# Reordered attention-output matmuls on the tensor engine, with a new head layout for `w_out` and `mixT` and a swap of two PSUM bank assignments

A Trainium2 kernel in raw Bass, reviewed for correctness before it was run.

## The reference

~~~python
import jax, jax.numpy as jnp
from jax import lax
import numpy as np
D_MODEL = 1024
BATCH = 1
SEQ = 2048
DEPTH = 1
CHUNK = 64
EPS = 1e-6
GLA_HEADS = 4
GLA_DK = 64
GLA_DV = 128
GLA_LOWRANK = 16
GLA_GATE_NORM = 16.0
GLA_QK = GLA_HEADS * GLA_DK
GLA_V = GLA_HEADS * GLA_DV
SWA_HEADS = 8
SWA_KV_HEADS = 2
SWA_HD = 64
SWA_WINDOW = 128
SWA_WIN_CHUNKS = max(1, SWA_WINDOW // CHUNK)
SWA_Q = SWA_HEADS * SWA_HD
SWA_KV = SWA_KV_HEADS * SWA_HD
MIX_WIDTH = GLA_V + SWA_Q
IN_SPLITS = (GLA_QK, GLA_QK, GLA_V, GLA_V, GLA_LOWRANK, SWA_Q, SWA_KV, SWA_KV)
IN_WIDTH = 2 * GLA_QK + 2 * GLA_V + GLA_LOWRANK + SWA_Q + 2 * SWA_KV
N_GROUPS = 4
EXP_PER_GROUP = 8
N_EXPERTS = N_GROUPS * EXP_PER_GROUP
TOP_K = 2
D_FF_EXPERT = 512
MOE_BLOCK = 256
kernel_name = "hymba_gla_swa_sink_hmoe_block"
def rms_norm(x, w):
    xf = x.astype(jnp.float32)
    y = xf * lax.rsqrt(jnp.mean(xf * xf, axis=-1, keepdims=True) + EPS)
    return (y * w.astype(jnp.float32)).astype(x.dtype)
def gla_chunked(q, k, v, log_a):
    B, S, H, dk = q.shape
    nC = S // CHUNK
    f32 = jnp.float32
    def to_chunks(t):
        return t.reshape(B, nC, CHUNK, H, t.shape[-1]).transpose(0, 3, 1, 2, 4).astype(f32)
    qc = to_chunks(q) * (dk ** -0.5)
    kc = to_chunks(k)
    vc = to_chunks(v)
    b = jnp.cumsum(to_chunks(log_a), axis=3)
    b_last = b[:, :, :, -1:]
    q_dec = qc * jnp.exp(b)
    k_inv = kc * jnp.exp(-b)
    k_end = kc * jnp.exp(b_last - b)
    causal = jnp.tril(jnp.ones((CHUNK, CHUNK), dtype=bool))
    att = jnp.einsum('bhnik,bhnjk->bhnij', q_dec, k_inv)
    att = jnp.where(causal, att, 0.0)
    o_intra = jnp.einsum('bhnij,bhnjv->bhniv', att, vc)
    d_state = jnp.einsum('bhnjk,bhnjv->bhnkv', k_end, vc)
    decay = jnp.exp(b_last[:, :, :, 0])
    def step(state, inp):
        dec, ds = inp
        return dec[..., None] * state + ds, state
    s0 = jnp.zeros((B, H, dk, vc.shape[-1]), f32)
    _, s_in = lax.scan(step, s0, (jnp.moveaxis(decay, 2, 0), jnp.moveaxis(d_state, 2, 0)))
    s_in = jnp.moveaxis(s_in, 0, 2)
    o_inter = jnp.einsum('bhnik,bhnkv->bhniv', q_dec, s_in)
    o = o_intra + o_inter
    return o.transpose(0, 2, 3, 1, 4).reshape(B, S, H, vc.shape[-1])
def swa_sink_alibi(q, k, v, sinks):
    B, S, Hq, d = q.shape
    Hkv = k.shape[2]
    R = Hq // Hkv
    nC = S // CHUNK
    W = SWA_WIN_CHUNKS
    qc = q.reshape(B, nC, CHUNK, Hkv, R, d)
    def band(t):
        tc = t.reshape(B, nC, CHUNK, Hkv, d)
        tp = jnp.pad(tc, ((0, 0), (W - 1, 0), (0, 0), (0, 0), (0, 0)))
        return jnp.concatenate([tp[:, w:w + nC] for w in range(W)], axis=2)
    kb = band(k)
    vb = band(v)
    s = jnp.einsum('bnigrd,bnjgd->bngrij', qc, kb, preferred_element_type=jnp.float32) * (d ** -0.5)
    i = jnp.arange(CHUNK)[:, None]
    j = jnp.arange(W * CHUNK)[None, :]
    dist = jnp.abs(i + (W - 1) * CHUNK - j).astype(jnp.float32)
    slopes = (2.0 ** (-8.0 * (jnp.arange(Hq, dtype=jnp.float32) + 1.0) / Hq)).reshape(Hkv, R)
    s = s - slopes[:, :, None, None] * dist
    valid = (jnp.arange(nC)[:, None] - (W - 1) + j // CHUNK) >= 0
    s = jnp.where(valid[None, :, None, None, None, :], s, -jnp.inf)
    sink = jnp.broadcast_to(sinks.astype(jnp.float32).reshape(1, 1, Hkv, R, 1, 1), s.shape[:-1] + (1,))
    p = jax.nn.softmax(jnp.concatenate([s, sink], axis=-1), axis=-1)[..., :-1]
    o = jnp.einsum('bngrij,bnjgd->bnigrd', p.astype(v.dtype), vb)
    return o.reshape(B, S, Hq * d)
def token_mixer(u, w_in, b_in, gla_w_a2, gla_b_a2, gla_norm_w, swa_sinks, w_out):
    B, S, _ = u.shape
    z = u @ w_in + b_in
    points = [int(p) for p in np.cumsum(IN_SPLITS)[:-1]]
    q_a, k_a, v_a, g_a, lr_a, q_b, k_b, v_b = jnp.split(z, points, axis=-1)
    log_a = jax.nn.log_sigmoid((lr_a @ gla_w_a2 + gla_b_a2).astype(jnp.float32)) / GLA_GATE_NORM
    o_a = gla_chunked(q_a.reshape(B, S, GLA_HEADS, GLA_DK), k_a.reshape(B, S, GLA_HEADS, GLA_DK),
                      v_a.reshape(B, S, GLA_HEADS, GLA_DV), log_a.reshape(B, S, GLA_HEADS, GLA_DK))
    o_a = o_a * lax.rsqrt(jnp.mean(o_a * o_a, axis=-1, keepdims=True) + EPS) * gla_norm_w.astype(jnp.float32)
    o_a = (o_a * jax.nn.silu(g_a.reshape(B, S, GLA_HEADS, GLA_DV).astype(jnp.float32)))
    o_a = o_a.reshape(B, S, GLA_V).astype(u.dtype)
    o_b = swa_sink_alibi(q_b.reshape(B, S, SWA_HEADS, SWA_HD), k_b.reshape(B, S, SWA_KV_HEADS, SWA_HD),
                         v_b.reshape(B, S, SWA_KV_HEADS, SWA_HD), swa_sinks).astype(u.dtype)
    return jnp.concatenate([o_a, o_b], axis=-1) @ w_out
def hier_moe(u, w_group, b_group, w_router, b_router, w_gate, w_up, w_down):
    B, S, D = u.shape
    T = B * S
    A = T * TOP_K
    hf = u.reshape(T, D)
    gp = jax.nn.softmax((hf @ w_group).astype(jnp.float32) + b_group.astype(jnp.float32), axis=-1)
    g_w, g_idx = lax.top_k(gp, 1)
    el = ((hf @ w_router).astype(jnp.float32) + b_router.astype(jnp.float32)).reshape(T, N_GROUPS, EXP_PER_GROUP)
    el = jnp.take_along_axis(el, g_idx[:, :, None], axis=1)[:, 0]
    e_val, e_idx = lax.top_k(el, TOP_K)
    gate = jax.nn.softmax(e_val, axis=-1) * g_w
    eid = (g_idx * EXP_PER_GROUP + e_idx).reshape(A)
    order = jnp.argsort(eid)
    eid_s = eid[order]
    tok_s = order // TOP_K
    gate_s = gate.reshape(A)[order]
    sizes = jnp.bincount(eid, length=N_EXPERTS)
    start = jnp.cumsum(sizes) - sizes
    psizes = (sizes + MOE_BLOCK - 1) // MOE_BLOCK * MOE_BLOCK
    pend = jnp.cumsum(psizes)
    pstart = pend - psizes
    dest = pstart[eid_s] + jnp.arange(A) - start[eid_s]
    n_blocks = -(-A // MOE_BLOCK) + N_EXPERTS
    x_pad = jnp.zeros((n_blocks * MOE_BLOCK, D), hf.dtype).at[dest].set(hf[tok_s])
    blk_e = jnp.minimum(jnp.searchsorted(pend, jnp.arange(n_blocks) * MOE_BLOCK, side='right'), N_EXPERTS - 1)
    def expert_block(args):
        xb, e = args
        return (jax.nn.silu(xb @ w_gate[e]) * (xb @ w_up[e])) @ w_down[e]
    y_pad = lax.map(expert_block, (x_pad.reshape(n_blocks, MOE_BLOCK, D), blk_e)).reshape(-1, D)
    y = y_pad[dest] * gate_s[:, None].astype(y_pad.dtype)
    out = jnp.zeros((T, D), y.dtype).at[tok_s].add(y)
    return out.reshape(B, S, D)
def setup_inputs(seed: int = 0) -> dict:
    key = jax.random.key(seed)
    ks = jax.random.split(key, 20)
    f32 = jnp.float32
    L, D = DEPTH, D_MODEL
    nrm = lambda k, shape, s: jax.random.normal(k, shape, f32) * s
    return {
        "x": jax.random.normal(ks[0], (BATCH, SEQ, D), f32),
        "norm1_w": 1.0 + nrm(ks[1], (L, D), 0.02),
        "w_in": nrm(ks[2], (L, D, IN_WIDTH), D ** -0.5),
        "b_in": nrm(ks[3], (L, IN_WIDTH), 0.01),
        "gla_w_a2": nrm(ks[4], (L, GLA_LOWRANK, GLA_QK), GLA_LOWRANK ** -0.5),
        "gla_b_a2": nrm(ks[5], (L, GLA_QK), 0.1),
        "gla_norm_w": 1.0 + nrm(ks[6], (L, GLA_DV), 0.02),
        "swa_sinks": nrm(ks[7], (L, SWA_HEADS), 0.5),
        "w_out": nrm(ks[8], (L, MIX_WIDTH, D), MIX_WIDTH ** -0.5),
        "norm2_w": 1.0 + nrm(ks[9], (L, D), 0.02),
        "w_group": nrm(ks[10], (L, D, N_GROUPS), D ** -0.5),
        "b_group": nrm(ks[11], (L, N_GROUPS), 0.01),
        "w_router": nrm(ks[12], (L, D, N_EXPERTS), D ** -0.5),
        "b_router": nrm(ks[13], (L, N_EXPERTS), 0.01),
        "w_gate": nrm(ks[14], (L, N_EXPERTS, D, D_FF_EXPERT), D ** -0.5),
        "w_up": nrm(ks[15], (L, N_EXPERTS, D, D_FF_EXPERT), D ** -0.5),
        "w_down": nrm(ks[16], (L, N_EXPERTS, D_FF_EXPERT, D), D_FF_EXPERT ** -0.5),
        "final_norm_w": 1.0 + nrm(ks[17], (D,), 0.02),
    }
def reference(x, norm1_w, w_in, b_in, gla_w_a2, gla_b_a2, gla_norm_w, swa_sinks, w_out, norm2_w,
              w_group, b_group, w_router, b_router, w_gate, w_up, w_down, final_norm_w):
    h = x
    for l in range(DEPTH):
        h = h + token_mixer(rms_norm(h, norm1_w[l]), w_in[l], b_in[l], gla_w_a2[l], gla_b_a2[l],
                            gla_norm_w[l], swa_sinks[l], w_out[l])
        h = h + hier_moe(rms_norm(h, norm2_w[l]), w_group[l], b_group[l], w_router[l], b_router[l],
                         w_gate[l], w_up[l], w_down[l])
    return rms_norm(h, final_norm_w)
_drawn_inputs = setup_inputs
def setup_inputs(seed=0):
    import zlib
    import numpy as np
    out = dict(_drawn_inputs(seed))
    spreads = {}
    factors = {'b_in': 2.802,
     'gla_norm_w': 3.571,
     'swa_sinks': 27.568,
     'b_group': 18.276,
     'b_router': 4.728,
     'final_norm_w': 8.285,
     'norm2_w': 3.578}
    for name, (base, spread) in spreads.items():
        noise = np.random.default_rng([zlib.crc32(name.encode()), seed]).standard_normal(out[name].shape)
        drawn = base * np.exp(spread * noise) if base else spread * noise
        out[name] = __import__('jax').numpy.asarray(drawn.astype(out[name].dtype))
    for name, factor in factors.items():
        out[name] = (out[name] * factor).astype(out[name].dtype)
    return out
~~~

## The kernel before

This version passed the check below.

Parts that the change does not touch are left out, as marked.

~~~python
from contextlib import ExitStack
import concourse.bass as bass
import numpy as np
from concourse import mybir
F32 = mybir.dt.float32
BF16 = mybir.dt.bfloat16
I32 = mybir.dt.int32
ALU = mybir.AluOpType
ACT = mybir.ActivationFunctionType
AX = mybir.AxisListType
P = 128
SEQ, D = 2048, 1024
NT = SEQ // P
KD = D // P
CHUNK = 64
EPS = 1e-6
HA, DK, DV, LOWRANK = 4, 64, 128, 16
HB, HD = 8, 64
WK = P + CHUNK
QKA, VA = HA * DK, HA * DV
NEG = -1.0e30
C_QK, C_V, C_G, C_LR, C_QB = 0, 2 * QKA, 2 * QKA + VA, 2 * QKA + 2 * VA, 2 * QKA + 2 * VA + LOWRANK
C_KB = C_QB + HB * HD
C_VB = C_KB + 2 * HD
IN_W = C_VB + 2 * HD
S_QB, S_KB, S_VB, S_LR = C_LR, C_LR + HB * HD, C_LR + HB * HD + 2 * HD, IN_W - LOWRANK
NG, EPG = 4, 8
NE = NG * EPG
NR = NG + NE
FF = 512
KF = FF // P
CAP = 256
NOV = 16
NSLOT = (NE + NOV) * CAP
TAIL = 32
WIDTHS = (P, P + TAIL // 2, P + TAIL, CAP)
def wait(eng, sem, n):
    if not (isinstance(n, int) and n <= 0):
        eng.wait_ge(sem, n)
def wait_apart(eng, rider, *waits):
    waits = [(sem, n if isinstance(n, int) else eng.compute_val(n)) for sem, n in waits
             if not (isinstance(n, int) and n <= 0)]
    eng.wait_ge(*rider)
    for sem, n in waits:
        eng.wait_ge(sem, n)
CREDIT = 16
class Semaphores:
    def __init__(self, nc, ctx):
        self.made, self.nc, self.ctx = {}, nc, ctx
    def __call__(self, name):
        if name not in self.made:
            self.made[name] = self.ctx.enter_context(self.nc.semaphore(name))
        return self.made[name]
JOBS = [
    ("qk", 0, {"qk_ready": (1, 1)}), ("qdki", 1, {"qdkiT_ready": (1, 1)}),
    ("u2Ta", 2, {"u2T_ready": (2, 1)}), ("u2Tb", 2, {"u2T_ready": (2, 2)}),
    ("att0", 1, {"att_ready": (2, 1)}), ("att1", 1, {"att_ready": (2, 2)}),
    ("dS0", 1, {"Smid_ready": (1, 1)}),
    ("dS1", 1, {"S_ready": (1, 1)}), ("v", 0, {"v_ready": (1, 1)}),
    ("router", 2, {"logits_ready": (1, 1)}),
    ("pTp", 1, {"pT_ready": (3, 1)}), ("pTc0", 1, {"pT_ready": (3, 2)}),
    ("pTc1", 1, {"pT_ready": (3, 3)}), ("g", 0, {"g_ready": (1, 1)}),
    ("og0", 1, {"og_taken": (2, 1)}), ("og1", 1, {"og_taken": (2, 2)}),
    ("ob0", 1, {"ob_taken": (2, 1)}), ("ob1", 1, {"ob_taken": (2, 2)}),
    ("kv", 0, {"kblr_taken": (1, 1), "vb_ready": (1, 1)}), ("mixAT", 1, {"mixAT_taken": (1, 1)}),
    ("la", 0, {"ls_ready": (1, 1)}), ("qb", 0, {"qbT_ready": (1, 1)}),
    ("xTa", -1, {"uT_ready": (2, 1)}), ("xTb", -1, {"uT_ready": (2, 2)}),
    ("wo0", 1, {"h_ready": (2, 1)}), ("wo1", 1, {"h_ready": (2, 2)}),
    ("s0", 0, {"s_taken": (4, 1)}), ("s1", 0, {"s_taken": (4, 2)}),
    ("s2", 0, {"s_taken": (4, 3)}), ("s3", 0, {"s_taken": (4, 4)}),
    ("bb", 0, {"decays_ready": (1, 1)}), ("bl", 0, {"dec_ready": (1, 1)}),
]
INDEX = {name: k for k, (name, _, _) in enumerate(JOBS)}
def mixer(nc, sem, bank, A, C, scratch, ctx):
    def sb(name, shape, dt=F32):
        return ctx.enter_context(nc.sbuf_tensor(name, shape, dt))
    w_in = sb("w_in_sb", [P, KD, IN_W])
    w_out = sb("w_out_sb", [P, KD, D])
    b_tm = sb("b_tm", [P, C_LR + 2 * HD + LOWRANK])
    b_fm = sb("b_fm", [P, 5])
    norm1 = sb("norm1_sb", [P, KD])
    gnorm = sb("gnorm_sb", [P, DV])
    w_a2 = sb("w_a2_sb", [LOWRANK + 1, QKA])
    sinks = sb("sinks_sb", [P, HB])
    w_r = sb("w_r_sb", [P, KD, NR])
    b_r = sb("b_r_sb", [P, NR])
    alibi = sb("alibi", [P, HB, WK])
    cums = sb("cums", [P, 2, P])
    cind = sb("cind", [P, 2])
    causal = sb("causal", [P, P], I32)
    neghalf = sb("neghalf", [P, HA])
    x = sb("x_sb", [P, D])
    h = sb("h_sb", [P, 2, D])
    xn = sb("xn", [P, D])
    v2 = sb("v2_sb", [P, D])
    junk = sb("junk", [P, D], BF16)
    uT = sb("uT", [P, KD, P])
    u2T = sb("u2T", [P, KD, P])
    ss = sb("ss", [P, 16])
    qk = sb("qk_sb", [P, 2 * QKA])
    v = sb("v_sb", [P, 2, VA])
    g = sb("g_sb", [P, VA])
    gm = sb("gm", [P, VA])
# ... lines 104 to 107 left out
    E = sb("decays", [P, 3, QKA])
# ... lines 109 to 114 left out
    S = sb("S", [P, 2, 2, DV])
    Smid = sb("Smid", [P, 2, DV])
    mixA = sb("mixA", [P, VA])
    mixT = sb("mixT", [P, KD, P])
    qbT = sb("qbT", [P, 4, P])
    kb = sb("kb_sb", [P, 2, WK])
    vb = sb("vb_sb", [P, 2, 2 * HD + LOWRANK])
    vlo = sb("vlo", [CHUNK, 2 * HD])
    sc = sb("sc", [P, HB, WK])
    pp = g_t[:, :].rearrange("p (h j) -> p h j", h=HB)
    sm = sb("sm", [P, 6, HB])
    pTp = sb("pTp", [P, 4, P])
    pTc = sb("pTc", [P, HB, P])
    nought = sb("nought", [P, 128])
    ident, norm2, logits = C["ident"], C["norm2"], C["logits"]
    m_, nm, sums, esink, den, rden = (sm[:, n, :] for n in range(6))
    b_tm_vb = b_tm[:, C_LR:C_LR + 2 * HD + LOWRANK]
    def loads(sp):
        sp.dma_start(x[:, :], A["x"][0:P, :]).then_inc(sem("x_loaded"), 16)
        first = [(ident, A["c_ident"]), (norm1[:, :], A["norm1_t"]), (norm2, A["norm2_t"]),
                 (C["tie"][:, :], A["c_tie"]),
                 (neghalf[:, :], A["c_neghalf"])]
        for dst, src in first:
            sp.dma_start(dst, src).then_inc(sem("first_consts"), 16)
        for lo, hi in ((0, C_V), (C_V, C_G), (C_G, C_LR), (C_LR, IN_W)):
            for dst, src, end in ((S_KB, C_KB, IN_W), (S_LR, C_LR, C_QB), (S_QB, C_QB, C_KB)) if lo == C_LR else ((lo, lo, hi),):
                sp.dma_start(w_in[:, :, dst:dst + end - src], A["w_in"][0, :, src:end].rearrange("(k p) n -> p k n", p=P))\
                    .then_inc(sem("w_qb_loaded" if src == C_QB else f"w_in_loaded{lo}"), 16)
            if lo == C_V:
                for dst, src in [(b_tm[:, 0:C_LR], A["b_in"][0:1, 0:C_LR].to_broadcast([P, C_LR])),
                                 (b_tm_vb[:, 0:2 * HD], A["b_in"][0:1, C_VB:IN_W].to_broadcast([P, 2 * HD])),
                                 (b_tm_vb[:, 2 * HD:], A["b_in"][0:1, C_LR:C_QB].to_broadcast([P, LOWRANK])),
                                 (b_fm[:, :], A["b_fm"]), (w_a2[:, :], A["w_a2"]),
                                 (sinks[:, :], A["swa_sinks"].to_broadcast([P, HB])),
                                 (gnorm[:, :], A["gla_norm_w"].to_broadcast([P, DV])),
                                 (cums[:, :, :], A["c_cums"]), (cind[:, :], A["c_cind"]),
                                 (causal[:, :], A["c_causal"]),
                                 (alibi[:, :, :], A["c_alibi"])]:
                    sp.dma_start(dst, src).then_inc(sem("consts"), 16)
                sp.wait_ge(sem("xn_ready"), 1)
                sp.dma_start(x[:, :], A["x"][P:2 * P, :]).then_inc(sem("x_loaded"), 16)
        sp.dma_start(w_out[:, :, :], A["w_out"][0].rearrange("(k p) n -> p k n", p=P)).then_inc(sem("w_out_loaded"), 16)
        sp.dma_start(w_r[:, :, 0:NG], A["w_group"][0].rearrange("(k p) n -> p k n", p=P)).then_inc(sem("w_out_loaded"), 16)
        sp.dma_start(w_r[:, :, NG:NR], A["w_router"][0].rearrange("(k p) n -> p k n", p=P)).then_inc(sem("w_out_loaded"), 16)
        sp.dma_start(b_r[:, 0:NG], A["b_group"].to_broadcast([P, NG])).then_inc(sem("w_out_loaded"), 16)
        sp.dma_start(b_r[:, NG:NR], A["b_router"].to_broadcast([P, NE])).then_inc(sem("w_out_loaded"), 16)
    def clear_y(sp, i):
        blocks = scratch["y"].rearrange("(b p) (r c) -> b p r c", p=P, c=128)
        src = nought[:, None, :].to_broadcast([P, D // 128, 128])
        n = NE // NT
        for m in range(n):
            for b in (2 * (n * i + m) + 1, 2 * NE + n * i + m):
                dst = blocks[b] if isinstance(b, int) else blocks[bass.ds(b, 1)].rearrange("o p r c -> (o p) r c")
                sp.dma_start(dst, src).then_inc(sem("y_cleared"), 16)
    FIRST, CONSTS, W_OUT = 5 * 16, 11 * 16, 5 * 16
    rider = (sem("first_consts"), FIRST)
    def tile_rows(ap, t):
        return ap[t * P:(t + 1) * P, :] if isinstance(t, int) else ap[bass.ds(t * P, P), :]
    def sp_iter(sp, i, par):
        if not isinstance(i, int) or 1 <= i < NT - 1:
            wait_apart(sp, rider, (sem("xn_ready"), i + 1))
            nxt = i + 1 if isinstance(i, int) else (i + 1) & (NT - 1)
            sp.dma_start(x[:, :], tile_rows(A["x"], nxt)).then_inc(sem("x_loaded"), 16)
        if not isinstance(i, int) or i < NT:
            clear_y(sp, i)
            wait_apart(sp, rider, (sem("h_stored"), 16 * (i - 1)),
                       (sem("v2_ready"), i - 1))
            sp.dma_start(h[:, par, :], tile_rows(A["x"], i)).then_inc(sem("xr_loaded"), 16)
        if not isinstance(i, int) or 1 <= i <= NT:
            wait_apart(sp, rider, (sem("h_ready"), 2 * i))
            sp.dma_start(tile_rows(scratch["h"], i - 1), h[:, 1 - par, :]).then_inc(sem("h_stored"), 16)
            wait_apart(sp, rider, (sem("v2_ready"), i))
            sp.dma_start(tile_rows(scratch["v2"], i - 1), v2[:, :]).then_inc(sem("v2_stored"), 16)
    def runs(k, i):
        lag = JOBS[k][1]
        return not isinstance(i, int) or 0 <= i - lag < NT + (lag < 0)
    def bank_free(k, i):
        j, it = k, i
        for _ in range(12):
            j -= 8
            if j < 0:
                j, it = j + len(JOBS), it - 1
            if isinstance(it, int) and it < -1:
                return []
            if runs(j, it):
# ... lines 200 to 202 left out
    def pe_iter(pe, i, par):
        bk = {name: bank[k % 8] for k, (name, _, _) in enumerate(JOBS)}
        def on(name):
            k = INDEX[name]
            if not runs(k, i):
                return False
            for s, n in bank_free(k, i):
                wait(pe, s, n)
            return True
        def transposes(name, src, n):
            for c in range(n):
                m = pe.transpose(bk[name][:, c * P:(c + 1) * P], src(c), ident)
            m.then_inc(sem(name + "_done"), 1)
        def project(name, lo, hi, col=0, stop_inc=True):
            for k in range(KD):
                m = pe.matmul(bk[name][:, col:col + hi - lo], uT[:, k, :], w_in[:, k, lo:hi],
# ... lines 219 to 250 left out
        for a in range(2):
            name = f"att{a}"
            if on(name):
                wait(pe, sem("qdkiT_ready"), i)
                r = slice(64 * a, 64 * a + 64)
                for pr in range(2):
                    m = pe.matmul(bk[name][:, pr * P:(pr + 1) * P], qdkiT[r, 2 + pr, :], qdkiT[r, pr, :],
                                  start=True, stop=True)
                m.then_inc(sem("att_done"), 1)
        for c in range(2):
            name = f"dS{c}"
            if runs(INDEX[name], i):
                wait_apart(pe, rider, *bank_free(INDEX[name], i), (sem("ke_ready"), i))
                r = slice(64 * c, 64 * c + 64)
                for hh in range(HA):
                    a, pr = hh % 2, hh // 2
                    m = pe.matmul(bk[name][64 * a:64 * a + 64, pr * DV:(pr + 1) * DV],
                                  ke[r, hh * DK:(hh + 1) * DK], v[r, 1 - par, hh * DV:(hh + 1) * DV],
                                  start=True, stop=True)
                m.then_inc(sem("dS_done"), 1)
        if on("v"):
            if isinstance(i, int) and i == 0:
                wait(pe, sem(f"w_in_loaded{C_V}"), 16)
            project("v", C_V, C_G).then_inc(sem("v_done"), 1)
        if on("router"):
            if isinstance(i, int):
                wait(pe, sem("w_out_loaded"), W_OUT)
            wait(pe, sem("u2T_ready"), 2 * (i - 2) + 2)
            for k in range(KD):
                m = pe.matmul(bk["router"][:, 0:NR], u2T[:, k, :], w_r[:, k, :], start=k == 0, stop=k == KD - 1)
            m.then_inc(sem("router_done"), 1)
        if on("pTp"):
            wait(pe, sem("p_ready"), 2 * i)
            transposes("pTp", lambda c: pp[:, 2 * c:2 * c + 2, :].rearrange("p h j -> p (h j)"), 4)
        for n in range(2):
            if on(f"pTc{n}"):
                transposes(f"pTc{n}", lambda c: sc[:, 4 * n + c, CHUNK:], 4)
        if on("g"):
            if isinstance(i, int) and i == 0:
                wait(pe, sem(f"w_in_loaded{C_G}"), 16)
            project("g", C_G, C_LR).then_inc(sem("g_done"), 1)
        for a in range(2):
            name = f"og{a}"
            if on(name):
                wait(pe, sem("att_ready"), 2 * (i - 1) + a + 1)
                wait(pe, sem("Smid_ready"), i)
                for pr in range(2):
                    hh = 2 * pr + a
                    o = slice(pr * DV, (pr + 1) * DV)
                    r = slice(64 * a, 64 * a + 64)
                    pe.matmul(bk[name][:, o], attm[:, hh, :], v[:, 1 - par, hh * DV:(hh + 1) * DV],
                              start=True, stop=False, skip_group_check=True)
                    pe.matmul(bk[name][0:64, o], qdkiT[r, pr, 0:64], S[r, 1 - par, pr, :],
                              start=False, stop=True, skip_group_check=True)
                    m = pe.matmul(bk[name][64:128, o], qdkiT[r, pr, 64:128], Smid[r, pr, :],
                                  start=False, stop=True, skip_group_check=True)
                m.then_inc(sem("og_done"), 1)
        for a in range(2):
            name = f"ob{a}"
            if on(name):
                wait(pe, sem("pT_ready"), 3 * i)
                wait(pe, sem("vlo_ready"), i - 1)
                r = slice(64 * a, 64 * a + 64)
                first_tile = isinstance(i, int) and i == 1
                for pr in range(4):
                    hh = 2 * pr + a
                    gg = hh // 4
                    m = pe.matmul(bk[name][r, pr * P:(pr + 1) * P], vb[:, 1 - par, gg * HD:(gg + 1) * HD],
                                  pTc[:, hh, :], start=True, stop=first_tile, skip_group_check=True)
                    if not first_tile:
                        vp = vlo[:, gg * HD:(gg + 1) * HD] if a == 0 else vb[64:128, par, gg * HD:(gg + 1) * HD]
                        m = pe.matmul(bk[name][r, pr * P:(pr + 1) * P], vp, pTp[r, pr, :],
                                      start=False, stop=True, skip_group_check=True)
                m.then_inc(sem("ob_done"), 1)
        if on("kv"):
            if isinstance(i, int) and i == 0:
                wait(pe, sem(f"w_in_loaded{C_LR}"), 2 * 16)
            project_T("kv", S_KB, S_VB, 0)
            project("kv", S_VB, IN_W, col=P).then_inc(sem("kv_done"), 1)
        if on("mixAT"):
            wait(pe, sem("mixA_ready"), i)
            transposes("mixAT", lambda c: mixA[:, c * P:(c + 1) * P], 4)
        if on("qb"):
            if isinstance(i, int) and i == 0:
                wait(pe, sem("w_qb_loaded"), 16)
            for m_ in range(4):
                m = project_T("qb", S_QB + m_ * P, S_QB + (m_ + 1) * P, m_ * P)
                if m_ == 0:
                    on("la")
                    wait(pe, sem("vb_ready"), i + 1)
                    pe.transpose(bk["la"][0:LOWRANK, QKA:QKA + P], vb[:, par, 2 * HD:], ident).then_inc(sem("lrT_done"), 1)
                if m_ == 2:
                    wait(pe, sem("lrT_ready"), i + 1)
                    pe.matmul(bk["la"][:, 0:QKA], lrT[:, :], w_a2[:, :], start=True, stop=True).then_inc(sem("la_done"), 1)
            m.then_inc(sem("qb_done"), 1)
        if (not isinstance(i, int) or i + 1 < NT) and on("xTa"):
            transpose_x(i + 1)
        for n in range(2):
            if on(f"wo{n}"):
                if isinstance(i, int) and i == 1 and n == 0:
                    wait(pe, sem("w_out_loaded"), W_OUT)
                wait(pe, sem("ob_taken"), 2 * i)
                wait(pe, sem("mixAT_taken"), i)
                for k in range(KD):
                    m = pe.matmul(bk[f"wo{n}"][:, :], mixT[:, k, :], w_out[:, k, n * 512:(n + 1) * 512],
                                  start=k == 0, stop=k == KD - 1)
                m.then_inc(sem("wo_done"), 1)
        for n in range(4):
            name, gg, r = f"s{n}", n // 2, slice(64 * (n % 2), 64 * (n % 2) + 64)
            if on(name):
                wait(pe, sem("qbT_ready"), i + 1)
                wait(pe, sem("kb_ready"), i + 1)
                for m_ in range(2):
                    m = pe.matmul(bk[name][:, m_ * WK:(m_ + 1) * WK], qbT[r, 2 * gg + m_, :], kb[r, gg, :], start=True, stop=True)
                m.then_inc(sem("s_done"), 1)
        if on("bb"):
# ... lines 367 to 369 left out
            m.then_inc(sem("bb_done"), 1)
        if on("bl"):
            for pr in range(2):
                m = pe.matmul(bk["bl"][:, 2 * pr:2 * pr + 2], ls[:, pr * P:(pr + 1) * P], cind[:, :],
                              start=True, stop=True)
            m.then_inc(sem("bl_done"), 1)
    BK = {name: bank[k % 8] for k, (name, _, _) in enumerate(JOBS)}
    def act_iter(act, i, par):
        old = not isinstance(i, int) or 1 <= i <= NT
        new = not isinstance(i, int) or i < NT
        def square(t):
            wait(act, sem("x_loaded"), 16 * (t + 1))
            wait(act, sem("ss2_ready"), t - 2)
            act.activation(junk[:, :], x[:, :], ACT.Square, accum_out=ss[:, 0:1]).then_inc(sem("ss1_ready"), 1)
        if isinstance(i, int) and i == 0:
            square(0)
        if old:
            wait(act, sem("qdki_done"), i)
            wait(act, sem("og_done"), 2 * (i - 1))
            act.activation(qdkiT[:, :, :].rearrange("p a b -> p (a b)"), BK["qdki"][:, :], ACT.Copy)\
                .then_inc(sem("qdkiT_ready"), 1)
            for n, (name, dst) in enumerate((("pTp", pTp[:, :, :]), ("pTc0", pTc[:, 0:4, :]), ("pTc1", pTc[:, 4:8, :]))):
                wait(act, sem(name + "_done"), i)
                wait(act, sem("ob_done"), 2 * (i - 1))
                act.activation(dst.rearrange("p a b -> p (a b)"), BK[name][:, :], ACT.Copy).then_inc(sem("pT_ready"), 1)
        if not isinstance(i, int) or i + 1 < NT:
            wait(act, sem("rstd1_ready"), i + 1)
            square(i + 1)
        if old:
            for a in range(2):
                wait(act, sem("og_done"), 2 * (i - 1) + a + 1)
                if a == 0:
                    wait(act, sem("ss1_ready"), min(i + 2, NT) if isinstance(i, int) else i + 2)
                for pr in range(2):
                    hh = 2 * pr + a
                    m = act.activation(junk[:, hh * DV:(hh + 1) * DV], BK[f"og{a}"][:, pr * DV:(pr + 1) * DV], ACT.Square,
                                       accum_out=ss[:, 4 + hh:5 + hh])
                m.then_inc(sem("ssg_ready"), 1)
            for a in range(2):
                wait(act, sem("ob_done"), 2 * (i - 1) + a + 1)
                wait(act, sem("wo_done"), 2 * (i - 1))
                r = slice(64 * a, 64 * a + 64)
                act.activation(mixT[r, 4:8, :].rearrange("p a b -> p (a b)"), BK[f"ob{a}"][r, :], ACT.Copy)\
                    .then_inc(sem("ob_taken"), 1)
        if new:
            wait(act, sem("kv_done"), i + 1)
            if isinstance(i, int) and i == 0:
                wait(act, sem("consts"), CONSTS)
                wait(act, sem("filled"), 5)
            wait(act, sem("qk_ready"), i + 1)
            act.activation(kb[0:64, 0, CHUNK:], BK["kv"][0:64, 0:P], ACT.Identity, bias=b_fm[0:64, 4:5])\
                .then_inc(sem("kb_halves"), 1)
            act.activation(kb[64:128, 1, CHUNK:], BK["kv"][64:128, 0:P], ACT.Identity, bias=b_fm[64:128, 4:5])\
                .then_inc(sem("kblr_taken"), 1)
        if old:
            wait(act, sem("mixAT_done"), i)
            act.activation(mixT[:, 0:4, :].rearrange("p a b -> p (a b)"), BK["mixAT"][:, :], ACT.Copy)\
                .then_inc(sem("mixAT_taken"), 1)
        if new:
            wait(act, sem("lrT_done"), i + 1)
            wait(act, sem("la_done"), i)
            act.activation(lrT[0:LOWRANK, :], BK["la"][0:LOWRANK, QKA:QKA + P], ACT.Copy).then_inc(sem("lrT_ready"), 1)
            wait(act, sem("la_done"), i + 1)
            wait(act, sem("ls_ready"), i)
            act.activation(la_t[:, :], BK["la"][:, 0:QKA], ACT.Abs).then_inc(sem("la_abs"), 1)
            act.wait_ge(sem("la_abs"), 2 * i + 1)
            act.activation(la_t[:, :], la_t[:, :], ACT.Exp, scale=-1.0).then_inc(sem("la_abs"), 1)
# ... lines 437 to 439 left out
            for n in range(4):
                m = act.activation(qbT[:, n, :], BK["qb"][:, n * P:(n + 1) * P], ACT.Identity, bias=b_fm[:, n:n + 1])
            m.then_inc(sem("qbT_ready"), 1)
            wait(act, sem("g_ready"), i + 1)
# ... lines 444 to 449 left out
        if old:
            wait(act, sem("h_ready"), 2 * i)
            wait(act, sem("ssg_ready"), 2 * i)
            act.activation(junk[:, :], h[:, 1 - par, :], ACT.Square, accum_out=ss[:, 8:9]).then_inc(sem("ss2_ready"), 1)
        if new:
            wait(act, sem("lsg_ready"), i + 1)
# ... lines 456 to 458 left out
            act.activation(E[:, 0:2, :].rearrange("p a b -> p (a b)"), BK["bb"][:, :], ACT.Exp)
            act.activation(E[:, 2, :], BK["bb"][:, 0:QKA], ACT.Exp, scale=-1.0).then_inc(sem("decays_ready"), 1)
            wait(act, sem("bl_done"), i + 1)
            wait(act, sem("S_ready"), i)
            act.activation(dec[:, :], BK["bl"][:, 0:4], ACT.Exp).then_inc(sem("dec_ready"), 1)
            wait(act, sem("nm_ready"), i + 1)
            for hh in range(HB):
                act.activation(sc[:, hh, :], sc[:, hh, :], ACT.Exp, bias=nm[:, hh:hh + 1], accum_out=sums[:, hh:hh + 1])
            act.activation(esink, esink, ACT.Exp).then_inc(sem("exps_ready"), 1)
    def dve_iter(v_, i, par):
        old = not isinstance(i, int) or 1 <= i <= NT
        new = not isinstance(i, int) or i < NT
# ... lines 471 to 484 left out
        if isinstance(i, int) and i == 0:
            dve.memset(nought[:, :], 0.0).then_inc(sem("filled"), 1)
            dve.memset(lrT[:, :], 1.0).then_inc(sem("filled"), 1)
            dve.memset(attm[:, :, :], 0.0).then_inc(sem("filled"), 1)
            dve.memset(S[:, 0, :, :], 0.0).then_inc(sem("filled"), 1)
            dve.memset(kb[:, :, 0:CHUNK], 0.0).then_inc(sem("filled"), 1)
            wait(v_, sem("first_consts"), FIRST)
            normalise_x(0)
            spread_x(0)
# ... lines 494 to 509 left out
        if new:
            if isinstance(i, int) and i == 0:
                wait(v_, sem("consts"), CONSTS)
            if not isinstance(i, int) or i >= 1:
                wait(v_, sem("s_done"), 4 * i)
                dve.tensor_copy(kb[:, :, 0:CHUNK], kb[:, :, P:WK])
            wait(v_, sem("qk_done"), i + 1)
            dve.tensor_tensor(qk[:, :], BK["qk"][:, :], b_tm[:, C_QK:C_V], ALU.add).then_inc(sem("qk_ready"), 1)
        if old2:
            for n, name in enumerate(("u2Ta", "u2Tb")):
# ... lines 520 to 524 left out
        if old:
            for a in range(2):
                if isinstance(i, int) and i == 1:
                    wait(v_, sem("filled"), 5)
                wait_apart(v_, rider, (sem("og_done"), 2 * (i - 1)),
                           (sem("att_done"), 2 * (i - 1) + a + 1))
                dve.copy_predicated(attm[:, a::2, :], causal[:, None, :].to_broadcast([P, 2, P]),
                                    BK[f"att{a}"][:, 0:2 * P].rearrange("p (a b) -> p a b", a=2))\
                    .then_inc(sem("att_ready"), 1)
        if old:
            wait(v_, sem("dS_done"), 2 * (i - 1) + 2)
            wait(v_, sem("dec_ready"), i)
            for pr in range(2):
                m = dve.scalar_tensor_tensor(Smid[:, pr, :], S[:, 1 - par, pr, :], dec[:, 2 * pr:2 * pr + 1],
                                             BK["dS0"][:, pr * DV:(pr + 1) * DV], ALU.mult, ALU.add)
            m.then_inc(sem("Smid_ready"), 1)
            v_.wait_ge(sem("Smid_ready"), i)
            for pr in range(2):
                m = dve.scalar_tensor_tensor(S[:, par, pr, :], Smid[:, pr, :], dec[:, 2 * pr + 1:2 * pr + 2],
                                             BK["dS1"][:, pr * DV:(pr + 1) * DV], ALU.mult, ALU.add)
            m.then_inc(sem("S_ready"), 1)
        if new:
            wait(v_, sem("v_done"), i + 1)
            dve.tensor_tensor(v[:, par, :], BK["v"][:, :], b_tm[:, C_V:C_G], ALU.add).then_inc(sem("v_ready"), 1)
            if not isinstance(i, int) or i + 1 < NT:
                normalise_x(i + 1)
        if old2:
            wait(v_, sem("router_done"), i - 1)
            t = i - 2
            dst = logits[:, t, :] if isinstance(t, int) else logits[:, bass.ds(t, 1), :].rearrange("p o n -> p (o n)")
            dve.tensor_tensor(dst, BK["router"][:, 0:NR], b_r[:, :], ALU.add).then_inc(sem("logits_ready"), 1)
        if new:
            wait(v_, sem("g_done"), i + 1)
            wait(v_, sem("gm_ready"), i)
            dve.tensor_tensor(g[:, :], BK["g"][:, :], b_tm[:, C_G:C_LR], ALU.add).then_inc(sem("g_ready"), 1)
        if old:
            wait(v_, sem("rstdg_ready"), i)
# ... lines 562 to 570 left out
        if new:
            wait(v_, sem("kblr_taken"), i + 1)
            wait(v_, sem("ob_done"), 2 * i)
            dve.tensor_tensor(vb[:, par, :], BK["kv"][:, P:2 * P + LOWRANK], b_tm_vb, ALU.add).then_inc(sem("vb_ready"), 1)
            if not isinstance(i, int) or i >= 1:
                dve.tensor_copy(vlo[:, :], vb[64:128, 1 - par, 0:2 * HD]).then_inc(sem("vlo_ready"), 1)
            wait(v_, sem("kb_halves"), i + 1)
            dve.tensor_copy(kb[64:128, 0, CHUNK:], kb[0:64, 0, CHUNK:])
# ... lines 579 to 585 left out
        if old:
            wait(v_, sem("xr_loaded"), 16 * i)
            for n in range(2):
                wait(v_, sem("wo_done"), 2 * (i - 1) + n + 1)
                hs = h[:, 1 - par, n * 512:(n + 1) * 512]
                dve.tensor_tensor(hs, BK[f"wo{n}"][:, :], hs, ALU.add).then_inc(sem("h_ready"), 1)
        if new:
            wait(v_, sem("g_ln"), i + 1)
            dve.scalar_tensor_tensor(g_t[:, :], g[:, :], 0.0, g_t[:, :], ALU.min, ALU.subtract).then_inc(sem("lsg_ready"), 1)
            wait(v_, sem("pTc1_done"), i)
            for n in range(4):
                wait(v_, sem("s_done"), 4 * i + n + 1)
                heads = slice(4 * (n // 2) + n % 2, 4 * (n // 2) + 4, 2)
                dve.scalar_tensor_tensor(sc[:, heads, :], BK[f"s{n}"][:, 0:2 * WK].rearrange("p (a b) -> p a b", a=2),
                                         HD ** -0.5, alibi[:, heads, :], ALU.mult, ALU.add).then_inc(sem("s_taken"), 1)
            v_.wait_ge(sem("s_taken"), 4 * i + 4)
            if isinstance(i, int) and i == 0:
# ... lines 603 to 610 left out
        if old:
            wait(v_, sem("rstd2_ready"), i)
            wait(v_, sem("v2_stored"), 16 * (i - 1))
            wait(v_, sem("u2Tb_done"), i - 1)
            dve.tensor_scalar(v2[:, :], h[:, 1 - par, :], ss[:, 9:10], None, ALU.mult).then_inc(sem("v2_ready"), 1)
    def pool_iter(po, i, par):
        old = not isinstance(i, int) or 1 <= i <= NT
        new = not isinstance(i, int) or i < NT
# ... lines 619 to 636 left out
        if new:
            if isinstance(i, int) and i == 0:
                wait(po, sem("consts"), CONSTS)
            wait(po, sem("mixA_ready"), i)
            wait(po, sem("sig_ready"), i + 1)
            pool.tensor_tensor(gm[:, :], g[:, :], g_t[:, :], ALU.mult).then_inc(sem("gm_step"), 1)
            po.wait_ge(sem("gm_step"), i + 1)
            pool.tensor_tensor(gm[:, :].rearrange("p (a b) -> p a b", a=HA), gm[:, :].rearrange("p (a b) -> p a b", a=HA),
                               gnorm[:, None, :].to_broadcast([P, HA, DV]), ALU.mult).then_inc(sem("gm_ready"), 1)
    return loads, sp_iter, pe_iter, act_iter, dve_iter, pool_iter
def pipeline(eng, step):
# ... lines 648 to 654 left out
def host_constants():
# ... lines 656 to 662 left out
    return {
# ... lines 664 to 670 left out
        "c_tie": np.tile(np.arange(EPG, 0, -1, dtype=np.float32), (P, 1)),
        "c_cols": np.tile(np.arange(NE, dtype=np.float32) * CAP, (P, 1)),
        "c_ovj": np.arange(NOV, dtype=np.float32)[None, :],
        "c_tok": (np.arange(NT)[None, :] * P + np.arange(P)[:, None]).astype(np.float32),
        "c_iota": np.tile(np.arange(P, dtype=np.float32), (P, 1)),
    }
def routing(nc, sem, bank, A, K, scratch, ctx):
    def sb(name, shape, dt=F32):
        return ctx.enter_context(nc.sbuf_tensor(name, shape, dt))
# ... lines 680 to 685 left out
    NCOL = NSLOT // P
# ... lines 687 to 695 left out
    OH = sb("OH", [P, 2, NT, NE])
# ... lines 697 to 706 left out
    def sp_loads(sp):
        wait(sp, sem("logits_ready"), NT)
        sp.wait_ge(sem("v2_stored"), 16 * NT)
        for dst, src in ((rank_c[:, :], A["c_rank"]), (cols[:, :], A["c_cols"]),
# ... lines 711 to 719 left out
    def pe_part(pe):
# ... lines 721 to 723 left out
        pe.matmul(bank[0][:, :], ones[:, :], flat(OHcum), start=False, stop=True)
        pe.matmul(bank[1][:, 0:NE], ones[:, :], tot[:, :], start=True, stop=True).then_inc(sem("ranks_done"), 1)
        for g in range(2 * NT):
            if g % PART == 0:
# ... lines 728 to 730 left out
    PART = 8
    def dve_part(v_):
        dve = nc.vector
        steps = [0]
        def link(ins):
            steps[0] += 1
            ins.then_inc(sem("route_steps"), 1)
            v_.wait_ge(sem("route_steps"), steps[0])
        v_.wait_ge(sem("logits_ready"), NT)
        v_.wait_ge(sem("v2_stored"), 16 * NT)
        v_.wait_ge(sem("h_stored"), 16 * NT)
# ... lines 742 to 831 left out
def experts(nc, sem, bank, A, K, scratch, W, ctx):
    def sb(name, shape, dt=F32):
        return ctx.enter_context(nc.sbuf_tensor(name, shape, dt))
# ... lines 835 to 842 left out
    G, U, XB, YB = bank[0:2], bank[2:4], bank[4:6], bank[6:8]
# ... lines 844 to 853 left out
    def store(sp, pre, w, row):
        stored = sem(f"{pre}y_stored")
        def rows(lo, n):
            return scratch["y"][row + lo:row + lo + n, :] if isinstance(row, int) else scratch["y"][bass.ds(row + lo, n), :]
        sp.dma_start(rows(0, P), y[:, 0, :]).then_inc(stored, 16)
        if w == P:
            sp.sem_inc(stored, 64)
        elif w <= P + TAIL:
            for j in range(4):
                sp.dma_start(rows(P, TAIL)[:, j * CAP:(j + 1) * CAP], y[j * TAIL:(j + 1) * TAIL, 1, 0:CAP]).then_inc(stored, 16)
        else:
            sp.dma_start(rows(P, P), y[:, 1, :]).then_inc(stored, 16)
            sp.sem_inc(stored, 48)
    def clear_xg(po):
        po.wait_ge(sem("logits_ready"), NT)
        po.wait_ge(sem("v2_stored"), 16 * NT)
        nc.gpsimd.memset(xg[:, 1, :], 0.0).then_inc(sem("xg_cleared"), 1)
# ... lines 871 to 914 left out
    def pe_chunk(pe, pre, n, w, next_x):
# ... lines 916 to 931 left out
        for half in range(2):
            after(pe, pre, ("yA_taken", "yD_taken")[half], 2 * n)
            for k in range(KF):
                m = pe.matmul(YB[half][:, :], hT[:, k, 0:P], wd[:, k, half * 512:(half + 1) * 512], start=k == 0, stop=k == KF - 1)
            m.then_inc(sem(pre + "d_done"), 2 if w == P and half == 0 else 1)
            if half == 0:
                next_x((2, 3))
    def act_chunk(act, pre, n):
# ... lines 940 to 944 left out
        for part in (1, 0):
            after(act, pre, "d_done", 3 * n + 2 - part)
            act.activation(y[:, part, 0:512], (YB, G)[part][0][:, :], ACT.Copy).then_inc(sem(pre + "yA_taken"), 1)
    def dve_x(v_, pre, n, steps):
        for j in steps:
# ... lines 950 to 981 left out
NYG = 4
def combine(nc, sem, A, K, scratch, W, ctx):
    def sb(name, shape, dt=F32):
        return ctx.enter_context(nc.sbuf_tensor(name, shape, dt))
# ... lines 986 to 996 left out
    TPQ = NT // 4
# ... lines 998 to 1056 left out
def program(nc, A):
    with ExitStack() as ctx:
        sem = Semaphores(nc, ctx)
        bank = [ctx.enter_context(nc.psum_tensor(f"bank{n}", [P, 512], F32)) for n in range(8)]
        def sb(name, shape, dt=F32):
            return ctx.enter_context(nc.sbuf_tensor(name, shape, dt))
# ... lines 1063 to 1066 left out
        K = {"ident": ident[:, :], "norm2": norm2[:, :], "logits": logits, "tie": tie, "gates": gates, "dest": dest[:, :],
             "idx": idx[:, :], "meta": meta}
        scratch = {"h": nc.dram_tensor("h_dram", (SEQ, D), F32).ap(), "v2": nc.dram_tensor("v2_dram", (SEQ, D), F32).ap(),
                   "y": nc.dram_tensor("y_dram", (NSLOT, D), F32).ap()}
        with ExitStack() as mem:
            mix_sp_loads, mix_sp, mix_pe, mix_act, mix_dve, mix_pool = mixer(nc, sem, bank, A, K, scratch, mem)
        wts = ctx.enter_context(nc.sbuf_tensor("wts", [P, 3 * KD * FF], F32))
# ... lines 1074 to 1222 left out
def kernel(**inputs):
# ... lines 1224 to 1234 left out
    A = {k: nc.dram_tensor(k + "_in", v.shape, mybir.dt.from_np(v.dtype), kind="ExternalInput").ap() for k, v in a.items()}
    A["out"] = nc.dram_tensor("out", (SEQ, D), F32, kind="ExternalOutput").ap()
# ... lines 1237 to 1240 left out
~~~

## The change

The change regroups the tensor engine's work for the gated-linear-attention output (`og`) and the sliding-window output (`ob`). Full-array matmuls are issued together, followed by the half-array ones, which can then overlap in different parts of the array. The `ob` matmuls now handle two heads each, with the key/value group choosing the output partitions. The lower half of `w_out` is loaded in a matching row order, and ACT evacuates all 128 partitions at once. The `router` and `v` jobs exchange banks so that `v` no longer waits for the evacuation of `qk`.

~~~diff
--- before.py
+++ after.py
@@ -55,10 +55,10 @@
     ("qk", 0, {"qk_ready": (1, 1)}), ("qdki", 1, {"qdkiT_ready": (1, 1)}),
     ("u2Ta", 2, {"u2T_ready": (2, 1)}), ("u2Tb", 2, {"u2T_ready": (2, 2)}),
     ("att0", 1, {"att_ready": (2, 1)}), ("att1", 1, {"att_ready": (2, 2)}),
     ("dS0", 1, {"Smid_ready": (1, 1)}),
-    ("dS1", 1, {"S_ready": (1, 1)}), ("v", 0, {"v_ready": (1, 1)}),
-    ("router", 2, {"logits_ready": (1, 1)}),
+    ("dS1", 1, {"S_ready": (1, 1)}), ("router", 2, {"logits_ready": (1, 1)}),
+    ("v", 0, {"v_ready": (1, 1)}),
     ("pTp", 1, {"pT_ready": (3, 1)}), ("pTc0", 1, {"pT_ready": (3, 2)}),
     ("pTc1", 1, {"pT_ready": (3, 3)}), ("g", 0, {"g_ready": (1, 1)}),
     ("og0", 1, {"og_taken": (2, 1)}), ("og1", 1, {"og_taken": (2, 2)}),
     ("ob0", 1, {"ob_taken": (2, 1)}), ("ob1", 1, {"ob_taken": (2, 2)}),
@@ -152,9 +152,12 @@
                                  (alibi[:, :, :], A["c_alibi"])]:
                     sp.dma_start(dst, src).then_inc(sem("consts"), 16)
                 sp.wait_ge(sem("xn_ready"), 1)
                 sp.dma_start(x[:, :], A["x"][P:2 * P, :]).then_inc(sem("x_loaded"), 16)
-        sp.dma_start(w_out[:, :, :], A["w_out"][0].rearrange("(k p) n -> p k n", p=P)).then_inc(sem("w_out_loaded"), 16)
+        sp.dma_start(w_out[:, 0:HA, :], A["w_out"][0, 0:VA, :].rearrange("(k p) n -> p k n", p=P)).then_inc(sem("w_out_loaded"), 16)
+        for gg in range(2):
+            rows = A["w_out"][0, VA + gg * 4 * HD:VA + (gg + 1) * 4 * HD, :]
+            sp.dma_start(w_out[gg * HD:(gg + 1) * HD, HA:KD, :], rows.rearrange("(c p) n -> p c n", p=HD)).then_inc(sem("w_out_loaded"), 16)
         sp.dma_start(w_r[:, :, 0:NG], A["w_group"][0].rearrange("(k p) n -> p k n", p=P)).then_inc(sem("w_out_loaded"), 16)
         sp.dma_start(w_r[:, :, NG:NR], A["w_router"][0].rearrange("(k p) n -> p k n", p=P)).then_inc(sem("w_out_loaded"), 16)
         sp.dma_start(b_r[:, 0:NG], A["b_group"].to_broadcast([P, NG])).then_inc(sem("w_out_loaded"), 16)
         sp.dma_start(b_r[:, NG:NR], A["b_router"].to_broadcast([P, NE])).then_inc(sem("w_out_loaded"), 16)
@@ -165,9 +168,9 @@
         for m in range(n):
             for b in (2 * (n * i + m) + 1, 2 * NE + n * i + m):
                 dst = blocks[b] if isinstance(b, int) else blocks[bass.ds(b, 1)].rearrange("o p r c -> (o p) r c")
                 sp.dma_start(dst, src).then_inc(sem("y_cleared"), 16)
-    FIRST, CONSTS, W_OUT = 5 * 16, 11 * 16, 5 * 16
+    FIRST, CONSTS, W_OUT = 5 * 16, 11 * 16, 7 * 16
     rider = (sem("first_consts"), FIRST)
     def tile_rows(ap, t):
         return ap[t * P:(t + 1) * P, :] if isinstance(t, int) else ap[bass.ds(t * P, P), :]
     def sp_iter(sp, i, par):
@@ -288,41 +291,43 @@
         if on("g"):
             if isinstance(i, int) and i == 0:
                 wait(pe, sem(f"w_in_loaded{C_G}"), 16)
             project("g", C_G, C_LR).then_inc(sem("g_done"), 1)
-        for a in range(2):
-            name = f"og{a}"
-            if on(name):
-                wait(pe, sem("att_ready"), 2 * (i - 1) + a + 1)
-                wait(pe, sem("Smid_ready"), i)
-                for pr in range(2):
-                    hh = 2 * pr + a
-                    o = slice(pr * DV, (pr + 1) * DV)
+        if on("og0") and on("og1"):
+            wait(pe, sem("att_ready"), 2 * (i - 1) + 2)
+            wait(pe, sem("Smid_ready"), i)
+            for hh in range(HA):
+                pr, a = hh // 2, hh % 2
+                pe.matmul(bk[f"og{a}"][:, pr * DV:(pr + 1) * DV], attm[:, hh, :], v[:, 1 - par, hh * DV:(hh + 1) * DV],
+                          start=True, stop=False, skip_group_check=True)
+            for pr in range(2):
+                o = slice(pr * DV, (pr + 1) * DV)
+                for a in range(2):
                     r = slice(64 * a, 64 * a + 64)
-                    pe.matmul(bk[name][:, o], attm[:, hh, :], v[:, 1 - par, hh * DV:(hh + 1) * DV],
-                              start=True, stop=False, skip_group_check=True)
-                    pe.matmul(bk[name][0:64, o], qdkiT[r, pr, 0:64], S[r, 1 - par, pr, :],
+                    pe.matmul(bk[f"og{a}"][0:64, o], qdkiT[r, pr, 0:64], S[r, 1 - par, pr, :],
                               start=False, stop=True, skip_group_check=True)
-                    m = pe.matmul(bk[name][64:128, o], qdkiT[r, pr, 64:128], Smid[r, pr, :],
+                    m = pe.matmul(bk[f"og{a}"][64:128, o], qdkiT[r, pr, 64:128], Smid[r, pr, :],
                                   start=False, stop=True, skip_group_check=True)
-                m.then_inc(sem("og_done"), 1)
-        for a in range(2):
-            name = f"ob{a}"
-            if on(name):
-                wait(pe, sem("pT_ready"), 3 * i)
-                wait(pe, sem("vlo_ready"), i - 1)
-                r = slice(64 * a, 64 * a + 64)
-                first_tile = isinstance(i, int) and i == 1
-                for pr in range(4):
-                    hh = 2 * pr + a
-                    gg = hh // 4
-                    m = pe.matmul(bk[name][r, pr * P:(pr + 1) * P], vb[:, 1 - par, gg * HD:(gg + 1) * HD],
-                                  pTc[:, hh, :], start=True, stop=first_tile, skip_group_check=True)
-                    if not first_tile:
+                    if pr == 1:
+                        m.then_inc(sem("og_done"), 1)
+        if on("ob0") and on("ob1"):
+            wait(pe, sem("pT_ready"), 3 * i)
+            wait(pe, sem("vlo_ready"), i - 1)
+            first_tile = isinstance(i, int) and i == 1
+            for a in range(2):
+                for gg in range(2):
+                    m = pe.matmul(bk[f"ob{a}"][gg * HD:(gg + 1) * HD, 0:2 * P], vb[:, 1 - par, gg * HD:(gg + 1) * HD],
+                                  pTc[:, 4 * gg + a:4 * gg + 4:2, :], start=True, stop=first_tile, skip_group_check=True)
+                if first_tile:
+                    m.then_inc(sem("ob_done"), 1)
+            if not first_tile:
+                for a in range(2):
+                    r = slice(64 * a, 64 * a + 64)
+                    for gg in range(2):
                         vp = vlo[:, gg * HD:(gg + 1) * HD] if a == 0 else vb[64:128, par, gg * HD:(gg + 1) * HD]
-                        m = pe.matmul(bk[name][r, pr * P:(pr + 1) * P], vp, pTp[r, pr, :],
+                        m = pe.matmul(bk[f"ob{a}"][gg * HD:(gg + 1) * HD, 0:2 * P], vp, pTp[r, 2 * gg:2 * gg + 2, :],
                                       start=False, stop=True, skip_group_check=True)
-                m.then_inc(sem("ob_done"), 1)
+                    m.then_inc(sem("ob_done"), 1)
         if on("kv"):
             if isinstance(i, int) and i == 0:
                 wait(pe, sem(f"w_in_loaded{C_LR}"), 2 * 16)
             project_T("kv", S_KB, S_VB, 0)
@@ -407,10 +412,9 @@
                 m.then_inc(sem("ssg_ready"), 1)
             for a in range(2):
                 wait(act, sem("ob_done"), 2 * (i - 1) + a + 1)
                 wait(act, sem("wo_done"), 2 * (i - 1))
-                r = slice(64 * a, 64 * a + 64)
-                act.activation(mixT[r, 4:8, :].rearrange("p a b -> p (a b)"), BK[f"ob{a}"][r, :], ACT.Copy)\
+                act.activation(mixT[:, 4 + a:8:2, :], BK[f"ob{a}"][:, 0:2 * P].rearrange("p (a b) -> p a b", a=2), ACT.Copy)\
                     .then_inc(sem("ob_taken"), 1)
         if new:
             wait(act, sem("kv_done"), i + 1)
             if isinstance(i, int) and i == 0:
~~~

## The check

The check is the build for the chip, then a run in the instruction-level simulator with its race detector on. The run must end, and the outputs must be finite and agree with the reference within bounds. The ways it can end:

A. it passes
B. a data race: two accesses to the same memory (SBUF, PSUM or DRAM) that nothing orders, a PSUM bank conflict among them
C. a semaphore race: a wait that different increments can meet, or an increment or clear that is not ordered with a wait and can change what the wait sees
D. deadlock or hang: instructions wait on each other for ever, whether the build finds the cycle, the simulator stops, or the run times out
E. NaN or inf turns up in an output or on the way
F. wrong values: finite, but they differ from the reference by more than the check allows
G. a read of memory that was never written or still holds another tile's data, or an access out of bounds
H. the build refuses the kernel: no space, an operand or instruction that the hardware rules do not allow, or a check of the builder such as low-precision accumulation
I. the chip stops the program with an error

## The review, before the run

**Least trusted: accumulation in the `og` banks.** The old loop finished one head's group (intra with `start=True`, then two `start=False` matmuls) before the next head opened in the same bank. The new code opens all four heads first: `for hh in range(HA)` with `bk[f"og{a}"][:, pr * DV:(pr + 1) * DV]` and `start=True, stop=False`.

Follow bank 6 (`og0`):
- hh=0 starts columns 0:128 on all partitions and sets their written-bits.
- hh=2 starts columns 128:256 of the same bank, on the same four quadrants. The Trainium skill's PSUM page says a `first_mm` matmul clears the bits of the whole 2 KiB bank on every quadrant it writes. The bits of columns 0:128 are now clear, though their data remain.
- The pr=0 inter matmuls, into `[0:64, o]` and `[64:128, o]` with `start=False`, find clear bits in columns 0:128. They overwrite instead of adding.
- The pr=1 matmuls on columns 128:256 find set bits and add correctly.

Bank 7 (`og1`) behaves the same way with hh=1 and hh=3. Heads 0 and 1 therefore lose `attm @ v`, the whole intra-chunk term, in every tile. For the first chunk of tile 0 the state `S` is zero, so those heads give exactly zero where the reference gives o_intra.

Each head is then RMS-normalised, gated and projected through `w_out`, so half of the GLA heads are wrong at full scale. The residual and expert routing inherit the error. Values stay finite, because overwritten data are real products and the norm carries EPS. `skip_group_check=True` silences the check that might have objected. The outcome depends on the simulator modelling the bank-wide clear, and it follows the written-bits.

**`ob` accumulation.** Two groups are open per bank, but gg=0 writes partitions 0:64 and gg=1 writes 64:128. These are different quadrants, so the second start leaves the first group's bits set. The later `pTp` matmuls cover the same columns 0:256. Safe.

**Head layout.** Column block k of `ob{a}` at partition 64·gg+d is head 4gg+2k+a. `mixT[:, 4 + a:8:2, :]` puts it in chunk 4+c with c=2k+a, so the head is 4gg+c. The load places row VA+(4gg+c)·64+d at partition 64·gg+d, chunk HA+c. They agree. `pTp[r, 2 * gg:2 * gg + 2, :]` holds the same heads, since `pTp` chunk 2gg+k, half a, is head 4gg+2k+a.

**Semaphore counts.**
- `w_out_loaded`: three `w_out` loads, two `w_r` and two `b_r` make seven, matching `7 * 16`.
- `og_done`: one increment per a at pr=1, after all of that bank's matmuls, in order a=0, a=1. ACT's `2 * (i - 1) + a + 1` still names the right bank.
- `ob_done`: two per tile, in both the `first_tile` branch and the other one.

**Bank swap.** `router` is now index 8 (bank 0, after `qk`) and `v` is index 9 (bank 1, after `qdki`). PE still issues `v` first, but they lie in different banks, so each bank's order matches JOBS. `v` waits for `qdkiT_ready`, which `att0` already awaited. `router` waits for `qk_ready`, which precedes `u2T_ready` on DVE. Skipped jobs at i=0, 1, NT and NT+1 fall back through `bank_free` correctly.

**Deadlock.** `og0` now also waits for `S_ready`, and `ob0` now waits for both `v_ready` and `logits_ready`. Each comes from DVE work needing PE jobs issued earlier and ACT work that precedes its wait on this trip's `og_done`. No cycle found.

**Buffer reuse.** `attm` and `qdkiT` are guarded by `og_done` at 2(i-1). `Smid`, `S` and `v` are rewritten only after `dS_done` or `v_done`, which follow the previous trip's `og` in PE order. `mixT` is guarded by `wo_done`. No race found.

**Build rules.** Moving operands of shape [K, 2, 128] feed a 256-column output, which is at most one bank. The element counts agree, and partition starts are 0 or 64. There is a small risk of a shape check.

Chances: A 10%, B 2%, C 1%, D 2%, E 1%, F 79%, G 1%, H 3%, I 1%.

Forecast: F.

## The result

The version gave wrong values.

~~~text
output 0 (1, 2048, 1024): relative error 1.162e+00 (under 2e-2 is asked for); farthest at (0, 241, 886): -32.23612976074219 for 22.83421516418457
~~~

## The repair

A later version passed the same check. Against the failing version:

~~~diff
--- before.py
+++ after.py
@@ -292,19 +292,19 @@
             if isinstance(i, int) and i == 0:
                 wait(pe, sem(f"w_in_loaded{C_G}"), 16)
             project("g", C_G, C_LR).then_inc(sem("g_done"), 1)
         if on("og0") and on("og1"):
             wait(pe, sem("att_ready"), 2 * (i - 1) + 2)
             wait(pe, sem("Smid_ready"), i)
             for hh in range(HA):
                 pr, a = hh // 2, hh % 2
                 pe.matmul(bk[f"og{a}"][:, pr * DV:(pr + 1) * DV], attm[:, hh, :], v[:, 1 - par, hh * DV:(hh + 1) * DV],
-                          start=True, stop=False, skip_group_check=True)
+                          start=pr == 0, stop=False, skip_group_check=True)
             for pr in range(2):
                 o = slice(pr * DV, (pr + 1) * DV)
                 for a in range(2):
                     r = slice(64 * a, 64 * a + 64)
                     pe.matmul(bk[f"og{a}"][0:64, o], qdkiT[r, pr, 0:64], S[r, 1 - par, pr, :],
                               start=False, stop=True, skip_group_check=True)
                     m = pe.matmul(bk[f"og{a}"][64:128, o], qdkiT[r, pr, 64:128], Smid[r, pr, :],
                                   start=False, stop=True, skip_group_check=True)
                     if pr == 1:
~~~

## Why

The fault is in the regrouped `og` matmuls. All four intra-chunk products are now issued first, each with `start=True, stop=False`, and the inter-chunk products that must add to them come afterwards with `start=False`.

Counting JOBS after the change, `og0` has index 14 and `og1` has index 15. With `bank[k % 8]` they use banks 6 and 7. Heads 0 and 2 share bank 6 in columns 0:128 and 128:256, and heads 1 and 3 share bank 7 in the same way. Every intra product writes all 128 partitions, so two heads share every quadrant of a bank.

The Trainium skill's PSUM page states that a starting matmul clears the written-bits, not the data, of the whole 2 KiB bank on each quadrant it writes. In bank 6 the order of events is:

1. hh=0 starts. Columns 0:128 hold its product and their bits are set.
2. hh=2 starts. The whole bank's bits are cleared, then those of columns 128:256 are set. Columns 0:128 keep their data with clear bits.
3. The two pr=0 products, into `[0:64, o]` and `[64:128, o]` with `start=False`, find clear bits and overwrite.
4. The pr=1 products find set bits and add correctly.

Bank 7 repeats this with hh=1 and hh=3. Heads 0 and 1 therefore lose `attm @ v` in every tile and keep only the state term. Heads 2 and 3 are correct.

The wrong sums stay finite. They pass through the per-head norm, the gate and `w_out` into `h`, then through the router and the experts. That accounts for a failure in value, with relative error 1.162 against the 2e-2 allowed and no other complaint.

The old loop was safe with the same `start=True` on every head. Each head's three matmuls finished before the next head in that bank started, so the clear touched only bits that nothing needed any more.

The repair is one line: `start=pr == 0`. Only hh=0 in bank 6 and hh=1 in bank 7 now start. Their clear covers the whole bank. When hh=2 and hh=3 arrive with `start=False`, their columns have clear bits, so they overwrite old data and set the bits. All the inter products then add. The two heads use disjoint columns, which this idiom requires. The fault itself is cured, because the arithmetic in PSUM becomes right.

The repair shown changes nothing else, and the repaired version passed. The `ob` regrouping, the new `w_out` row order, the `mixT` evacuation, the count `7 * 16` and the `router`/`v` swap are therefore not causes. The `ob` banks also hold two open groups, but these write partitions 0:64 and 64:128, which are different quadrants.

The evidence does not settle why the farthest element is (0, 241, 886), nor how much of the 1.162 comes directly from the lost term and how much from changed expert choices. No intermediate tensor is shown.

## On a chip

Yes, it would do harm: the Trainium skill's PSUM page reports, as measured on trn2, that a second starting matmul in the same bank and quadrant makes the first group's next accumulating matmul overwrite its partial sum, with no error raised. The chip would return wrong numbers silently; this version was not run on a chip.

## The review in hindsight

The review named the cause and the right letter. The deciding step was following one bank by columns and quadrants: "The bits of columns 0:128 are now clear, though their data remain." From there it followed which later `start=False` matmuls find clear bits, and so which heads lose their intra term.

It also separated `og` from `ob`, where two groups in one bank are harmless because they lie in different quadrants. The passing repair, which leaves `ob` alone, bears that out.

One remark has no support in what is printed: that `skip_group_check=True` "silences the check that might have objected". Nothing shown says what that check tests, and the flag was on these matmuls before the change too. The forecast did not rest on it.

## What to carry to other kernels

When matmuls are reordered so that several accumulation groups are open together, list for each PSUM bank and 32-partition quadrant every starting matmul and every later accumulating one. If a start falls between another group's start and its last accumulation, the earlier partial sum is lost, even when the columns are disjoint. For groups open together in disjoint columns, one remedy is to give the start flag to the first matmul issued in each bank and quadrant they share and to no later one; a start clears no bits in quadrants it does not write.
